# A change to a kernel

A Trainium2 kernel in Tile for eight cores. Each change is traced through the code before it is run; then its result is given, and at the end why.

## The inputs

From the reference program:

~~~python
D_MODEL = 1024
BATCH = 1
SEQ = 512
DEPTH = 2
MLA_HEADS = 8
MLA_Q_LORA = 256
MLA_KV_LORA = 128
MLA_NOPE = 64
MLA_ROPE = 32
MLA_V = 64
MLA_WIDTH = MLA_HEADS * MLA_V
DIFF_HEADS = 4
DIFF_HEAD_DIM = 64
DIFF_WIDTH = DIFF_HEADS * 2 * DIFF_HEAD_DIM
DIFF_ROT = DIFF_HEAD_DIM // 4
ROPE_THETA = 500000.0
Q_BLOCK = 128
DEEPNORM_ALPHA = (2 * DEPTH) ** 0.25
DEEPNORM_BETA = (8 * DEPTH) ** -0.25
LN_EPS = 1e-5
RMS_EPS = 1e-6
IN_SPLITS = (MLA_Q_LORA, MLA_KV_LORA, MLA_ROPE, MLA_WIDTH,
             DIFF_WIDTH, DIFF_WIDTH, DIFF_WIDTH, DIFF_WIDTH, 2 * D_MODEL)
IN_COLS = sum(IN_SPLITS)
kernel_name = "hybrid_mla_diffattn_gated_deepnorm"
_drawn_inputs = setup_float32
def setup_float32(seed: int = 0) -> dict:
    key = jax.random.key(0)
    ks = jax.random.split(key, 16)
    f32 = jnp.float32
    def nrm(k, shape, scale):
        return jax.random.normal(k, shape, f32) * scale
    return {
        "x": jax.random.normal(ks[0], (BATCH, SEQ, D_MODEL), f32),
        "w_in": nrm(ks[1], (DEPTH, D_MODEL, IN_COLS), D_MODEL ** -0.5),
        "g_q": 1.0 + nrm(ks[2], (DEPTH, MLA_Q_LORA), 0.02),
        "w_q_up": nrm(ks[3], (DEPTH, MLA_Q_LORA, MLA_HEADS * (MLA_NOPE + MLA_ROPE)), MLA_Q_LORA ** -0.5),
        "g_kv": 1.0 + nrm(ks[4], (DEPTH, MLA_KV_LORA), 0.02),
        "w_kv_up": nrm(ks[5], (DEPTH, MLA_KV_LORA, MLA_HEADS * (MLA_NOPE + MLA_V)), MLA_KV_LORA ** -0.5),
        "diff_lambda": nrm(ks[6], (DEPTH, 4, DIFF_HEAD_DIM), 0.1),
        "g_diff": 1.0 + nrm(ks[7], (DEPTH, 2 * DIFF_HEAD_DIM), 0.02),
        "w_branch_a": nrm(ks[8], (DEPTH, MLA_WIDTH, D_MODEL), MLA_WIDTH ** -0.5),
        "w_branch_b": nrm(ks[9], (DEPTH, DIFF_WIDTH, D_MODEL), DIFF_WIDTH ** -0.5),
        "b_merge": nrm(ks[10], (DEPTH, 2 * D_MODEL), 0.02),
        "w_out": nrm(ks[11], (DEPTH, D_MODEL, D_MODEL), D_MODEL ** -0.5 * DEEPNORM_BETA),
        "ln_gamma": 1.0 + nrm(ks[12], (DEPTH, D_MODEL), 0.02),
        "ln_beta": nrm(ks[13], (DEPTH, D_MODEL), 0.02),
    }
def setup_float32(seed=0):
    import zlib
    import numpy as np
    out = dict(_drawn_inputs(seed))
    spreads = {}
    factors = {'g_q': 8.0,
     'w_q_up': 3.677,
     'g_kv': 8.0,
     'w_kv_up': 3.32,
     'diff_lambda': 3.052,
     'g_diff': 8.0,
     'w_branch_a': 3.306,
     'b_merge': 8.0}
    for name, (base, spread) in spreads.items():
        noise = np.random.default_rng([zlib.crc32(name.encode()), seed]).standard_normal(out[name].shape)
        drawn = base * np.exp(spread * noise) if base else spread * noise
        out[name] = __import__('jax').numpy.asarray(drawn.astype(out[name].dtype))
    for name, factor in factors.items():
        out[name] = (out[name] * factor).astype(out[name].dtype)
    return out
def setup_inputs():
    return {k: jnp.asarray(v).astype(jnp.bfloat16) for k, v in setup_float32(0).items()}
~~~

## The kernel

This version passes the check below. Parts that the changes do not touch are left out, as marked.

~~~python
import math
import numpy as np
from concourse import mybir
import concourse.bass as bass
BF = mybir.dt.bfloat16
HF = mybir.dt.float16
F32 = mybir.dt.float32
AF = mybir.ActivationFunctionType
ALU = mybir.AluOpType
AX = mybir.AxisListType
ROPE_THETA = 500000.0
ALPHA = 4 ** 0.25
G8 = [list(range(8))]
DEPTH = 2
def input_shard_spec():
    c8 = ("core_a", "core_b", "hbm")
    return {
        "w_q_up": (None, None, c8),
        "w_kv_up": (None, None, c8),
    }
def _angles(half):
    inv = ROPE_THETA ** (-np.arange(half, dtype=np.float32) / np.float32(half))
    return np.arange(512, dtype=np.float32)[:, None] * inv.astype(np.float32)[None, :]
def _tables():
    ang = _angles(16)
# ... lines 26 to 49 left out
def place(ops, tiles, pools):
    LAT = {True: 0.08, False: 0.2}
    by = {o[0]: o for o in ops}
    succ = {o[0]: [] for o in ops}
    for o in ops:
        for d in o[3]:
            succ[d].append(o[0])
    rank = {}
    def tail(n):
        if n not in rank:
            rank[n] = by[n][2] + by[n][8] + max([tail(m) + LAT[by[m][1] == by[n][1]] for m in succ[n]], default=0.0)
        return rank[n]
    for o in ops:
        tail(o[0])
    users = {}
    for o in ops:
        for k in o[7]:
            users.setdefault(k, set()).add(o[0])
    end, free, held = {}, {}, {p: [] for p in pools}
    left = [o[0] for o in ops]
    while left:
        ready = []
        for n in left:
            o = by[n]
            if any(d not in end for d in o[3]):
                continue
            t = max([free.get(o[1], 0.0), o[5]] + [end[d] + by[d][8] + LAT[by[d][1] == o[1]] for d in o[3]])
            if o[6]:
                p = o[6][0]
                q = held[p][-pools[p][1]:]
                if len(q) == pools[p][1]:
                    if any(m not in end for m in users[q[0]]):
                        continue
                    t = max([t] + [end[m] + 0.1 for m in users[q[0]]])
            ready.append((t, -rank[n], n))
        assert ready, left
        ready.sort()
        t, r, n = ready[0]
        for t2, r2, n2 in ready[1:]:
            if by[n2][1] == by[n][1] and r2 < r and t2 < t + 0.6 * by[n][2]:
                t, r, n = t2, r2, n2
        o = by[n]
        if o[6]:
            tiles[o[6][1]] = (o[6][2] if len(o[6]) > 2 else pools[o[6][0]][0])()
            held[o[6][0]].append(o[6][1])
        o[4]()
        end[n] = free[o[1]] = t + o[2]
        left.remove(n)
def kernel(tc, ins, outs):
# ... lines 99 to 105 left out
    pair_d = nc.inline_tensor(pair_np, name="pair_d")
    import ml_dtypes
    idb_d = nc.inline_tensor(np.eye(128).astype(ml_dtypes.bfloat16), name="idb_d")
    pid = nc.sync.partition_id()
    hd = pid // 2
    w_in = ins["w_in"]
    with tc.sbuf_pool(name="const", bufs=1) as cp, \
# ... lines 113 to 116 left out
            tc.tile_pool(name="ps_s", bufs=4, space=bass.MemoryType.PSUM) as ps_s, \
            tc.tile_pool(name="ps_t", bufs=2, space=bass.MemoryType.PSUM) as ps_t, \
            tc.tile_pool(name="ps_a", bufs=2, space=bass.MemoryType.PSUM) as ps_a:
        def pS():
            return ps_s.tile([128, 512], F32, name="pS", tag="s")
        def pA():
            return ps_a.tile([128, 512], F32, name="pA", tag="a")
        def pT(dt=HF):
            return ps_t.tile([128, 1024], dt, name="pT", tag="t")
# ... lines 126 to 128 left out
        def ld(out, in_):
            if hold[0]:
                held.append((ld, out, in_))
                return None
            return nc.sync.dma_start(out=out, in_=in_)
        def cld(out, in_):
            if hold[0]:
                held.append((cld, out, in_))
                return None
            i = ld(out=out, in_=in_)
            if len(chain) >= DEPTH:
                tc.add_manual_dep(i.ins, chain[-DEPTH].ins.name, mybir.DependencyInfo(mybir.DependencyClass.Sync, mybir.DependencyReason.DATA), reason="paced load")
            chain.append(i)
            return i
        xall = cp.tile([128, 4, 1024], BF, name="xall", tag="big8")
        idb = cp.tile([128, 128], BF, name="idb")
        wc = wp.tile([128, 8, 512], BF, name="wc")
        nc.gpsimd.memset(wc[:, :, 416:512], 0.0)
        def load_c(l):
            for j in range(2):
                (cld if l else ld)(out=wc[:, 4 * j:4 * j + 4, 0:416], in_=w_in[l, j * 512:(j + 1) * 512, 0:416].rearrange("(k p) c -> p k c", p=128))
        def load_mla(l):
            w = wp.tile([128, 2, 96], BF, name=f"wqraw{l}")
            ld(out=w[:], in_=ins["w_q_up"][l, :, :].rearrange("(k p) c -> p k c", p=128))
            wkv = wp.tile([128, 128], BF, name=f"wkv{l}")
            ld(out=wkv[:], in_=ins["w_kv_up"][l, :, :])
            return w, wkv
        wqs = [wp.tile([128, 2, 128], BF, name=f"wq{l}") for l in range(2)]
        def prep_mla(l, after=None):
            w, wq = mraw[l][0], wqs[l]
            m_ = [nc.gpsimd.tensor_copy(out=wq[:, :, 0:96], in_=w[:]),
                  nc.gpsimd.tensor_scalar_mul(out=wq[:, :, 96:112], in0=w[:, :, 80:96], scalar1=-1.0),
                  nc.gpsimd.tensor_copy(out=wq[:, :, 112:128], in_=w[:, :, 64:80])]
            if after is not None:
                for i in m_:
                    tc.add_manual_dep(i.ins, after.ins.name, mybir.DependencyInfo(mybir.DependencyClass.NoSync, mybir.DependencyReason.SCHED_ONLY), reason="order")
        bases = (928, 1440, 1952, 2464)
        def load_d(l, j):
            w = wp.tile([128, 8, 128], BF, name=f"wd{j}", tag=f"wd{j}")
            cld(out=w[:], in_=w_in[l, :, bass.ds(hd * 128 + bases[j], 128)].rearrange("(k p) c -> p k c", p=128))
            return w
        def load_ga(l):
            wga = wp.tile([128, 8, 64], BF, name="wga", tag="wga")
            cld(out=wga[:], in_=w_in[l, :, bass.ds(pid * 64 + 416, 64)].rearrange("(k p) c -> p k c", p=128))
            return wga
        def load_gates(l):
            wg = wp.tile([128, 8, 256], BF, name="wg", tag="wg")
            for j in range(2):
                cld(out=wg[:, 4 * j:4 * j + 4, :], in_=w_in[l, j * 512:(j + 1) * 512, bass.ds(pid * 256 + 2976, 256)].rearrange("(k p) c -> p k c", p=128))
            return wg
        def load_branches(l):
            wbb = wp.tile([128, 4, 1024], BF, name="wbb", tag="wbb")
            for j in range(2):
                cld(out=wbb[:, 2 * j:2 * j + 2, :], in_=ins["w_branch_b"][l, j * 256:(j + 1) * 256, :].rearrange("(h v) c -> v h c", v=128))
            wba = wp.tile([128, 4, 1024], BF, name="wba", tag="wba")
            for j in range(2):
                cld(out=wba[:, 2 * j:2 * j + 2, :], in_=ins["w_branch_a"][l, j * 256:(j + 1) * 256, :].rearrange("(h v) c -> v h c", v=128))
            return wba, wbb
        def load_out(l):
            wo = wp2.tile([128, 8, 1024], BF, name="wo", tag="wo")
            for j in range(4):
                cld(out=wo[:, 2 * j:2 * j + 2, :], in_=ins["w_out"][l, j * 256:(j + 1) * 256, :].rearrange("(k p) c -> p k c", p=128))
            return wo
        load_c(0)
        cs = cp.tile([128, 2, 512], HF, name="cs")
        nc.gpsimd.memset(cs[:, 0, :], 1.0)
        nc.gpsimd.memset(cs[:, 1, :], 0.0)
        ld(out=idb[:], in_=idb_d[:, :])
        xo = cp.tile([128, 512], BF, name="xo")
        ld(out=xo[:], in_=ins["x"][0, bass.ds(pid * 64, 64), :].rearrange("t (h c) -> (t h) c", h=2))
        krt = cp.tile([128, 64], F32, name="krt")
        gqk = cp.tile([128, 2, 256], BF, name="gqk")
        nc.gpsimd.memset(gqk[64:128, :, 128:256], 0.0)
        for t in range(4):
            ld(out=xall[:, t, :], in_=ins["x"][0, t * 128:(t + 1) * 128, :])
            if t == 1:
                ld(out=krt[64:128, :], in_=kr_d[bass.ds(pid * 64, 64), :])
            if t == 2:
                ld(out=gqk[0:64, :, :].rearrange("p l c -> p (l c)"), in_=ins["g_q"][:, :].rearrange("l c -> (l c)").partition_broadcast(64))
        ld(out=gqk[64:128, :, 0:128], in_=ins["g_kv"][:, :].rearrange("l c -> (l c)").partition_broadcast(64).rearrange("p (l c) -> p l c", l=2))
        hmat = cp.tile([128, 4, 128], HF, name="hmat")
        ld(out=hmat[:], in_=hm_d[:, :, :])
        idh, perm = hmat[:, 0, :], hmat[:, 1, :]
        wd = [None] * 4
        wd[1] = load_d(0, 1)
        wd[0] = load_d(0, 0)
# ... lines 215 to 217 left out
        tm = cp.tile([128, 512], F32, name="tm")
        nc.gpsimd.memset(tm[0:64, :], 1.0 / math.sqrt(96.0))
        ld(out=tm[64:128, :], in_=tm_d[:, :])
        wga = load_ga(0)
        dl = cp.tile([128, 2, 4, 64], BF, name="dl")
        ld(out=dl[:], in_=ins["diff_lambda"][:, :, :].rearrange("l a d -> (l a d)").partition_broadcast(128))
        gdr = cp.tile([128, 2, 128], BF, name="gdr")
# ... lines 225 to 228 left out
        bmr = cp.tile([128, 2, 2], BF, name="bmr")
        for l in range(2):
            ld(out=bmr[:, l, :], in_=ins["b_merge"][l, bass.ds(pid * 256, 256)].rearrange("(j p) -> p j", p=128))
        wg = load_gates(0)
        mraw.append(load_mla(1))
        wba, wbb = load_branches(0)
        pmat = cp.tile([128, 2, 128], HF, name="pmat")
        ld(out=pmat[:], in_=pm_d[:, :, :])
        pair = cp.tile([128, 128], F32, name="pair")
        ld(out=pair[:], in_=pair_d[:, :])
        lng = cp.tile([128, 2, 2, 512], BF, name="lng")
# ... lines 240 to 243 left out
        hold[0] = False
        def release(after):
            chain.clear()
            for n, (fn, o, i) in enumerate(held[:-1]):
                i_ = (cld if n >= len(held) - 4 else nc.sync.dma_start)(out=o, in_=i)
                if n < 2:
                    tc.add_manual_dep(i_.ins, after.ins.name, mybir.DependencyInfo(mybir.DependencyClass.Sync, mybir.DependencyReason.DATA), reason="paced load")
        negh = cp.tile([128, 2], F32, name="negh")
        nc.gpsimd.memset(negh[:], -0.5)
        ybs = [cp.tile([128, 8, 64], HF, name=f"ybs{l}") for l in range(2)]
        for l in range(2):
            nc.gpsimd.memset(ybs[l][:], 0.0)
        yhl = [cp.tile([128, 2, 64], HF, name=f"yhl{t}") for t in range(4)]
        for t in range(4):
            nc.gpsimd.memset(yhl[t][:], 0.0)
        wz = cp.tile([128, 512], BF, name="wz")
        nc.vector.memset(wz[:], 0.0)
        def warm(T, n, w=512):
            for _ in range(n):
                nc.tensor.matmul(T[:, 0:w], lhsT=wz[:, 0:128], rhs=wz[:, 0:w], start=True, stop=True)
        order = tc.manual_schedule(engines={mybir.EngineType.PE, mybir.EngineType.DVE, mybir.EngineType.Activation})
        order.__enter__()
        pid_t = nc.tensor.partition_id()
        pid_v = nc.vector.partition_id()
        par_s = nc.scalar.partition_id() % 2
        par_v = pid_v % 2
        par_t = pid_t % 2
        C = pA()
        warm(C, 5)
        xTo0 = cp.tile([128, 8, 64], BF, name="xTo0")
        tp_ = pT(BF)
        for j in range(4):
            nc.tensor.transpose(tp_[:, j * 128:(j + 1) * 128], xo[:, j * 128:(j + 1) * 128], idb[:])
        nc.vector.tensor_copy(out=xTo0[:].rearrange("p (k h) f -> p k h f", h=2), in_=tp_[:, 0:512].rearrange("p (k f h) -> p k h f", k=4, h=2))
        xT = cp.tile([128, 8, 512], BF, name="xT0", tag="xTbig")
        def x_tr(T, t):
            for k in range(8):
                nc.tensor.transpose(T[:, k * 128:(k + 1) * 128], xall[:, t, k * 128:(k + 1) * 128], idb[:])
        def x_ev(T, t):
            iv = T[:].rearrange("p (k f) -> p k f", k=8)
            (nc.scalar.copy if t == 3 else nc.vector.tensor_copy)(out=xT[:, :, t * 128:(t + 1) * 128], in_=iv)
        def xt_tile():
            return ps_s.tile([128, 1024], BF, name="xt", tag="s")
# ... lines 287 to 291 left out
        def c_mm(C, lhs, wc, KO, i0, n):
            i = i0
            for k in range(8):
                for h in range(2):
                    nc.tensor.matmul(C[h * 64:(h + 1) * 64, 0:256], lhsT=lhs(k), rhs=wc[:, KO[k], h * 256:(h + 1) * 256], start=i == 0, stop=i == n - 1)
                i += 1
        colls, blocks = {}, {}
        def enter(key, outs_, n):
            blocks[key] = tc.collective(replica_groups=G8, shared_outs=[o[:] for o in outs_], sems=n, stream=key)
            colls[key] = blocks[key].__enter__()
        def close(key):
            blocks[key].__exit__(None, None, None)
        def a2a(dst, src, i):
            cc = colls["y"]
            inc = cc.remote_dma_broadcast_einops(dst, src, remote_sem=cc.sems[i], rearrange="R P S F -> S P R F")
            cc.wait_inc(cc.sems[i], inc, acquire=[dst])
        KT = [(k % 2) * 4 + k // 2 for k in range(8)]
        KO = list(range(8))
        c_mm(C, lambda k: xTo0[:, k, :], wc, KT, 0, 8)
        bmh = cp.tile([128, 2, 2], F32, name="bmh")
        lam_init = [0.8 - 0.6 * math.exp(-0.3 * i) for i in range(2)]
        lpr = cp.tile([128, 2, 2, 64], F32, name="lpr")
        dlv = dl[:].rearrange("p l (a b) d -> p l a b d", b=2)
        nlam = cp.tile([128, 2], F32, name="nlam")
        lsum = cp.tile([128, 4], F32, name="lsum")
        lexp = cp.tile([128, 4], F32, name="lexp")
        late, khi = {}, []
        vd_last = [None]
        def late_loads(after):
            chain.clear()
            late["wba"], late["wbb"] = load_branches(1)
            for i in range(2):
                tc.add_manual_dep(chain[i].ins, after.ins.name, mybir.DependencyInfo(mybir.DependencyClass.Sync, mybir.DependencyReason.DATA), reason="paced load")
            late["wo"] = load_out(1)
        for l in range(2):
            last = l == 1
            nv = 1 if last else 2
            junk = sp.tile([128, 512], F32, name="junk")
            wq_d, wk_d, wv_d, wgb = wd
            wkv = mraw[l][1]
            def xq(k, a=0, n=256):
                return xT[:, k, bass.ds(par_t * 256 + a, n)]
            ops = []
            def op(name, eng, dur, deps, fn, rel=0.0, alloc=None, uses=(), lat=0.0):
                ops.append((name, eng, dur, tuple(deps), fn, rel, alloc, tuple(uses), lat))
            PS = {}
            PM = 0.263
            YP = 128
            GD = HF if last else F32
            R = dict(q=8.2, kdb=0.0, qd=4.9, vd=10.3, ga=11.0, gb=12.5, gm=14.0) if l == 0 else dict(q=0.0, kdb=0.0, qd=0.0, vd=0.0, ga=0.0, gb=0.0, gm=0.0)
            qk = sp.tile([128, 768], HF, name="qk")
            qkc = sp.tile([128, 768], HF, name="qkc")
            qks = sp.tile([128, 768], HF, name="qks")
            qkr = sp.tile([128, 768], HF, name="qkr")
            ds = [sp.tile([128, 2], F32, name=f"ds{u}") for u in range(2)]
            rs = [sp.tile([128, 1], F32, name=f"rs{t}") for t in range(4)]
            rr = [sp.tile([128, 1], F32, name=f"rr{t}") for t in range(4)]
            gts = [sp.tile([128, 8, 64], GD, name=f"gts{l}{j}") for j in range(2)]
            gtg = [sp.tile([128, 8, 64], GD, name=f"gtg{l}{j}") for j in range(2)]
            ob = [sp.tile([128, 128], F32, name=f"ob{u}") for u in range(2)]
            o2 = [sp.tile([128, 128], F32, name=f"o2{u}") for u in range(2)]
            dr = [sp.tile([128, 2], F32, name=f"dr{u}") for u in range(2)]
            obm = [sp.tile([128, 1], F32, name=f"obm{u}") for u in range(2)]
            obr = [sp.tile([128, 1], F32, name=f"obr{u}") for u in range(2)]
            yb = [sp.tile([128, 128], HF, name=f"yb{u}") for u in range(2)]
            gsab = sp.tile([128, 512], F32, name="gsab")
            th = sp.tile([128, 512], F32, name="th")
            VD = sp.tile([128, 4, 128], HF, name="VD")
            V = sp.tile([128, 2, 256], HF, name="V")
            kh = sp.tile([128, 512], HF, name="kh")
            qh = sp.tile([128, 512], HF, name="qh")
            kl = sp.tile([128, 512], HF, name="kl")
            qf = sp.tile([128, 512], F32, name="qf")
            ql = sp.tile([128, 512], HF, name="ql")
            yas = sp.tile([YP, 8, 64], HF, name=f"yas{l}")
            yag = cp.tile([YP, 8, 64], HF, name=f"yag{l}")
            ybg = cp.tile([128, 8, 64], HF, name="ybg", tag="ybg")
            cg = sp.tile([128, 2, 2, 2, 512], HF, name="cg")
            mm_ = nc.tensor.matmul
            qs = bass.ds(par_v * 256, 256)
            ms = [sp.tile([128, 1], F32, name="ms")]
            rstd = sp.tile([128, 1], F32, name="rstd")
            ra = sp.tile([128, 32], F32, name="ra")
            rb = sp.tile([128, 32], F32, name="rb")
            cl = sp.tile([128, 256], F32, name="cl")
            chl = sp.tile([128, 2, 256], HF, name="chl")
            csend = sp.tile([128, 8, 64], HF, name="csend")
            def f():
                nc.scalar.activation(out=junk[0:64, 0:256], in_=C[0:64, 0:256], func=AF.Square, scale=1.0 / 16.0, accum_out=ms[0][0:64, :])
                nc.scalar.activation(out=junk[64:128, 0:128], in_=C[64:128, 0:128], func=AF.Square, scale=1.0 / math.sqrt(128.0), accum_out=ms[0][64:128, :])
            op("csq", "A", 0.6, [], f)
            def f():
                nc.gpsimd.tensor_scalar_add(out=rstd[:], in0=ms[0][:], scalar1=1e-6)
                pw.append(nc.gpsimd.tensor_tensor(out=rstd[:], in0=rstd[:], in1=negh[:, 0:1], op=ALU.pow))
            pw = []
            op("crs", "G", 0.8, ["csq"], f)
            def f():
                nc.vector.tensor_mul(out=ra[64:128, :], in0=C[64:128, 128:160], in1=krt[64:128, 0:32])
                nc.vector.tensor_mul(out=rb[64:128, 0:16], in0=C[64:128, 144:160], in1=krt[64:128, 32:48])
                nc.vector.tensor_mul(out=rb[64:128, 16:32], in0=C[64:128, 128:144], in1=krt[64:128, 48:64])
            op("ckr", "D", 0.3, ["csq"], f)
            def f():
                nc.vector.scalar_tensor_tensor(out=cl[:], in0=C[:, 0:256], scalar=rstd[:], in1=gqk[:, l, :], op0=ALU.mult, op1=ALU.mult)
                nc.vector.tensor_add(out=cl[64:128, 192:224], in0=ra[64:128, :], in1=rb[64:128, :])
                nc.vector.tensor_add(out=cl[64:128, 224:256], in0=ra[64:128, :], in1=rb[64:128, :])
                nc.vector.tensor_copy(out=chl[:, 0, :], in_=cl[:])
                nc.vector.tensor_sub(out=chl[:, 1, :], in0=cl[:], in1=chl[:, 0, :])
            op("ccl", "D", 1.55, ["crs", "ckr"], f)
            def f():
                for s in range(2):
                    for j in range(2):
                        o = (s * 2 + j) * 128
                        nc.tensor.transpose(PS["ct"][:, o:o + 128], chl[:, s, j * 128:(j + 1) * 128], idh)
            op("ctr", "P", 0.3, ["ccl"], f, alloc=("t", "ct"), uses=["ct"])
            def f():
                cs_i = nc.vector.tensor_copy(out=csend[:], in_=PS["ct"][:, 0:512].rearrange("p (k f) -> p k f", k=8))
                cc = colls["c"]
                inc = cc.remote_dma_broadcast_einops(cg[:].rearrange("p s j g (r f) -> p (s j g) r f", r=8), csend[:], remote_sem=cc.sems[0], repeat="R p k f -> S p k R f")
                cc.wait_inc(cc.sems[0], inc, acquire=[cg[:]])
                close("c")
                enter("y", [yag, ybg] + gtg, 4)
                if l == 0:
                    release(cs_i)
            op("cg", "D", 0.35, ["ctr"], f, uses=["ct"], lat=5.2)
            def f():
                for k in range(4):
                    mm_(PS["KD"][:], lhsT=wk_d[:, KO[k], :], rhs=xT[:, k, :], start=k == 0, stop=False)
            if l == 0:
                for t in range(1, 4):
                    op(f"xt{t}", "P", 0.5, [f"xt{t - 1}"] if t > 1 else [], lambda t=t: x_tr(PS[f"xt{t}"], t), rel=(0.0, 0.0, 0.5, 1.5)[t], alloc=("s", f"xt{t}", xt_tile), uses=[f"xt{t}"])
                    op(f"xc{t}", "A" if t == 3 else "D", 0.95 if t == 3 else 0.6, [f"xt{t}"], lambda t=t: x_ev(PS[f"xt{t}"], t), uses=[f"xt{t}"])
                op("kw", "P", 0.6, ["xt3"], lambda: warm(PS["KD"], 2), rel=2.0, alloc=("s", "KD"), uses=["KD"])
# ... lines 424 to 427 left out
            def f():
                for k in range(4, 8):
                    mm_(PS["KD"][:], lhsT=wk_d[:, KO[k], :], rhs=xT[:, k, :], start=False, stop=k == 7)
            op("kdb", "P", 4 * PM, ["kda"], f, rel=R["kdb"], uses=["KD"])
            op("kde", "A", 0.5, ["kdb"], lambda: nc.scalar.copy(out=qk[:, 256:768], in_=PS["KD"][:]), uses=["KD"])
            def f():
                for k in range(8):
                    mm_(PS["QD"][:, 0:256], lhsT=wq_d[:, KO[k], :], rhs=xq(k), start=k == 0, stop=k == 7)
            op("qd", "P", 4.2 * PM, ["kdb"], f, rel=R["qd"], alloc=("s", "QD"), uses=["QD"])
            op("qde", "D", 0.35, ["qd"], lambda: nc.vector.tensor_scalar_mul(out=qk[:, 0:256], in0=PS["QD"][:, 0:256], scalar1=0.125), uses=["QD"])
            op("rk", "P", PM, ["kde"], lambda: mm_(PS["RK"][:], lhsT=perm, rhs=qk[:, 256:768], start=True, stop=True), alloc=("s", "RK"), uses=["RK"])
            op("rq", "P", PM / 2, ["qde"], lambda: mm_(PS["RQ"][:, 0:256], lhsT=perm, rhs=qk[:, 0:256], start=True, stop=True), alloc=("s", "RQ"), uses=["RQ"])
            op("kc", "D", 0.35, ["kde"], lambda: nc.vector.tensor_mul(out=qkc[:, 256:768], in0=qk[:, 256:768], in1=cs[:, 0, :]))
            op("qc", "D", 0.2, ["qde"], lambda: nc.vector.tensor_mul(out=qkc[:, 0:256], in0=qk[:, 0:256], in1=cs[:, 0, qs]))
# ... lines 442 to 445 left out
            for t in range(4):
                def f(t=t):
                    for k in range(8):
                        vd_last[0] = mm_(PS["VD"][:, t * 128:(t + 1) * 128], lhsT=xT[:, k, t * 128:(t + 1) * 128], rhs=wv_d[:, KO[k], :], start=k == 0, stop=k == 7)
                    if l == 1 and t == 2:
                        late_loads(vd_last[0])
                op(f"vd{t}", "P", 0.53, [f"vd{t - 1}"] if t else ["kdb"], f, rel=R["vd"], alloc=("a", "VD") if t == 0 else None, uses=["VD"])
            op("vde", "A", 0.5, ["vd3"], lambda: nc.scalar.copy(out=VD[:], in_=PS["VD"][:].rearrange("p (t v) -> p t v", t=4)), uses=["VD"])
            for t in range(4):
                def f(t=t):
                    for k in range(8):
                        mm_(PS["G"][:, t * 64:(t + 1) * 64], lhsT=xT[:, k, t * 128:(t + 1) * 128], rhs=wga[:, KO[k], :], start=k == 0, stop=k == 7)
                op(f"ga{t}", "P", 0.3, [f"ga{t - 1}"] if t else ["vd0"], f, rel=R["ga"], alloc=("a", "G") if t == 0 else None, uses=["G"])
            for u in range(2):
                def f(u=u):
                    for k in range(8):
                        mm_(PS["G"][:, 256 + u * 128:256 + (u + 1) * 128], lhsT=xq(k, u * 128, 128), rhs=wgb[:, KO[k], :], start=k == 0, stop=k == 7)
                op(f"gb{u}", "P", 0.53, ["ga3" if u == 0 else "gb0"], f, rel=R["gb"], uses=["G"])
            op("gth", "A", 0.5, ["gb1"], lambda: nc.scalar.activation(out=th[:], in_=PS["G"][:], func=AF.Tanh, scale=0.5), uses=["G"])
            op("gs", "D", 0.6, ["gth"], lambda: nc.vector.scalar_tensor_tensor(out=gsab[:], in0=th[:], scalar=1.0, in1=PS["G"][:], op0=ALU.add, op1=ALU.mult), uses=["G"])
            gsb = sp.tile([128, 256], F32, name="gsb")
            def f():
                for u in range(2):
                    nc.gpsimd.tensor_mul(out=gsb[:, u * 128:(u + 1) * 128], in0=gsab[:, 256 + u * 128:256 + (u + 1) * 128], in1=gdr[:, l, :])
            op("gsb", "G", 0.85, ["gs"] + (["lam1"] if l == 0 else []), f)
            def soft_ops(n, sdep, rs_ap, out_key, ev):
                st_ = {}
                def f1():
                    st_["nm"] = pp.tile([128, 1], F32, name="nm", tag="nm")
                    nc.vector.reduce_max(st_["nm"][:], PS[n][:], axis=AX.X, negate=True)
                def f2():
                    st_["P"] = pp.tile([128, 512], HF, name="P", tag="P")
                    nc.scalar.activation(out=st_["P"][:], in_=PS[n][:], func=AF.Exp, bias=st_["nm"][:], accum_out=rs_ap)
                def f3():
                    for k in range(4):
                        nc.tensor.transpose(PS["T" + n][:, k * 128:(k + 1) * 128], st_["P"][:, k * 128:(k + 1) * 128], idh)
                def f4():
                    st_["PT"] = pp.tile([128, 4, 128], HF, name="PT", tag="PT")
                    iv = PS["T" + n][:, 0:512].rearrange("p (k f) -> p k f", k=4)
                    if ev == "A":
                        nc.scalar.copy(out=st_["PT"][:], in_=iv)
                    else:
                        nc.vector.tensor_copy(out=st_["PT"][:], in_=iv)
                op("x" + n, "D", 0.6, [sdep], f1, uses=[n])
                op("e" + n, "A", 0.67, ["x" + n], f2, uses=[n])
                op("t" + n, "P", 0.26, ["e" + n], f3, alloc=("t", "T" + n), uses=["T" + n])
                op(out_key, ev, 0.5 if ev == "A" else 0.35, ["t" + n], f4, uses=["T" + n])
                return st_
            sdst = []
            for u in range(2):
                for m in range(2):
                    n = f"S{u}{m}"
                    def f(u=u, m=m, n=n):
                        ml_ = slice(m * 64, (m + 1) * 64)
                        mm_(PS[n][:], lhsT=qkr[ml_, u * 128:(u + 1) * 128], rhs=qkr[ml_, 256:768], start=True, stop=True)
                    op("m" + n, "P", PM, ["ka", "qa"] + (["mS00"] if n != "S00" else []), f, alloc=("s", n), uses=[n])
                    st_ = soft_ops(n, "m" + n, ds[u][:, m:m + 1], "p" + n, "D")
                    def f(u=u, m=m, st_=st_):
                        o = u * 256 + m * 128
                        for k in range(4):
                            mm_(PS[f"OD{u}"][:, o:o + 128], lhsT=st_["PT"][:, k, :], rhs=VD[:, k, :], start=k == 0, stop=k == 3)
                    op(f"v{n}", "P", 0.26, ["p" + n, "vde"] + ([f"v{sdst[-1]}"] if m else ["ga0"]), f, alloc=(("a", "s")[u], f"OD{u}") if not m else None, uses=[f"OD{u}"])
                    sdst.append(n)
            def f():
                i = 0
                for s in range(2):
                    for j in range(2):
                        mm_(PS["Q"][:], lhsT=wq[:, j, :], rhs=cg[:, s, j, 0, :], start=i == 0, stop=i == 3)
                        i += 1
            op("q", "P", 4 * PM, ["cg", "wqp"], f, rel=R["q"], alloc=("s", "Q"), uses=["Q"])
            def f():
                for s in range(2):
                    mm_(PS["K"][0:64, :], lhsT=wkv[:, 0:64], rhs=cg[:, s, 0, 1, :], start=s == 0, stop=s == 1)
            op("k", "P", 2 * PM, ["q"], f, alloc=("s", "K"), uses=["K"])
            def f():
                for t in range(4):
                    for s in range(nv):
                        mm_(PS["VO"][:, t * 64:(t + 1) * 64], lhsT=cg[:, s, 0, 1, t * 128:(t + 1) * 128], rhs=wkv[:, 64:128], start=s == 0, stop=s == nv - 1)
            op("v", "P", 0.3, ["k"], f, alloc=("s", "VO"), uses=["VO"])
            op("khr", "G", 0.6, ["cg"], lambda: nc.gpsimd.tensor_copy(out=kh[64:128, :], in_=cg[64:128, 0, 1, 1, :]), rel=R["q"])
            if last:
                op("qh", "D", 0.6, ["q"], lambda: nc.vector.tensor_mul(out=qh[:], in0=PS["Q"][:], in1=tm[:]), uses=["Q"])
                op("kh", "A", 0.5, ["k"], lambda: nc.scalar.copy(out=kh[0:64, :], in_=PS["K"][0:64, :]), uses=["K"])
                sdeps = ["qh", "kh", "khr"]
            else:
# ... lines 531 to 533 left out
                op("kl", "D", 0.6, ["kh"], lambda: nc.vector.tensor_sub(out=kl[0:64, :], in0=PS["K"][0:64, :], in1=kh[0:64, :]), uses=["K"])
                op("klr", "G", 0.6, ["khr"], lambda: khi.append(nc.gpsimd.tensor_copy(out=kl[64:128, :], in_=cg[64:128, 1, 1, 1, :])))
                op("ql", "D", 0.6, ["qh"], lambda: nc.vector.tensor_sub(out=ql[:], in0=qf[:], in1=qh[:]))
                sdeps = ["qh", "kh", "khr", "kl", "klr", "ql"]
            def f():
                nc.scalar.copy(out=V[:, 0, :], in_=PS["VO"][:, 0:256])
# ... lines 540 to 542 left out
            for t in range(4):
                n = f"M{t}"
                def f(t=t, n=n):
                    sl = slice(t * 128, (t + 1) * 128)
                    mm_(PS[n][:], lhsT=qh[:, sl], rhs=kh[:], start=True, stop=last)
                    if not last:
                        mm_(PS[n][:], lhsT=qh[:, sl], rhs=kl[:], start=False, stop=False)
                        mm_(PS[n][:], lhsT=ql[:, sl], rhs=kh[:], start=False, stop=True)
                op("m" + n, "P", PM if last else 3 * PM, sdeps, f, alloc=("s", n), uses=[n])
                st_ = soft_ops(n, "m" + n, rs[t][:], "p" + n, "A" if t == 3 else "D")
                def f(t=t, st_=st_):
                    i = 0
                    for k in range(4):
                        for s in range(nv):
                            mm_(PS[f"O{t % 2}"][:, t * 64:(t + 1) * 64], lhsT=st_["PT"][:, k, :], rhs=V[:, s, k * 64:(k + 1) * 64], start=i == 0, stop=i == 4 * nv - 1)
                            i += 1
                op("v" + n, "P", 0.13 * nv, ["p" + n, "vh" if last else "vl"] + ([f"y{t - 2}"] if t > 1 else []), f, alloc=("s", f"O{t}") if t < 2 else None, uses=[f"O{t % 2}"])
                def f(t=t):
                    Ot = PS[f"O{t % 2}"][:, t * 64:(t + 1) * 64]
                    nc.vector.scalar_tensor_tensor(out=yhl[t][:, bass.ds(par_v, 1), :].rearrange("p o v -> p (o v)"), in0=Ot, scalar=rr[t][:], in1=gsab[:, t * 64:(t + 1) * 64], op0=ALU.mult, op1=ALU.mult)
                op(f"r{n}", "D", 0.08, ["e" + n], lambda t=t: nc.vector.reciprocal(rr[t][:], rs[t][:]))
                op(f"y{t}", "D", 0.2, ["v" + n, "gs", f"r{n}"], f, uses=[f"O{t % 2}"])
            for h in range(2):
                def f(h=h):
                    for t in (2 * h, 2 * h + 1):
                        nc.tensor.transpose(PS["ya"][0:YP, t * 128:(t + 1) * 128], yhl[t][:].rearrange("p o v -> p (o v)"), idh)
                op(f"yt{h}", "P", 0.14, ["y0", "y1", "pM3"] if h == 0 else ["y2", "y3", "yt0"], f, alloc=("t", "ya") if h == 0 else None, uses=["ya"])
            op("ye0", "A", 0.27, ["yt0"], lambda: nc.scalar.copy(out=yas[:, 0:4, :], in_=PS["ya"][0:YP, 0:256].rearrange("p (s f) -> p s f", s=4)), uses=["ya"])
            def f():
                nc.vector.tensor_copy(out=yas[:, 4:8, :], in_=PS["ya"][0:YP, 256:512].rearrange("p (s f) -> p s f", s=4))
                a2a(yag[:], yas[:], 0)
            op("ye1", "D", 0.2, ["yt1", "ye0"], f, uses=["ya"], lat=5.0)
            for u in range(2):
                def f(u=u):
                    nc.vector.reciprocal(dr[u][:], ds[u][:])
                    nc.vector.tensor_scalar_mul(out=dr[u][:, 1:2], in0=dr[u][:, 1:2], scalar1=nlam[:, l:l + 1])
# ... lines 579 to 582 left out
                def f(u=u):
                    nc.gpsimd.tensor_scalar(out=obr[u][:], in0=obm[u][:], scalar1=1e-5, scalar2=(1.0 - lam_init[l]) ** -2, op0=ALU.add, op1=ALU.mult)
                    nc.gpsimd.tensor_tensor(out=obr[u][:], in0=obr[u][:], in1=negh[:, 0:1], op=ALU.pow)
                op(f"or{u}", "G", 0.85, [f"oq{u}"], f)
                op(f"yb{u}", "D", 0.27, [f"or{u}", "gsb"], lambda u=u: nc.vector.scalar_tensor_tensor(out=yb[u][:], in0=ob[u][:], scalar=obr[u][:], in1=gsb[:, u * 128:(u + 1) * 128], op0=ALU.mult, op1=ALU.mult))
            def f():
                for u in range(2):
                    nc.tensor.transpose(PS["yb"][:, u * 128:(u + 1) * 128], yb[u][:], idh)
            op("ybt", "P", 0.14, ["yb0", "yb1"], f, alloc=("t", "yb"), uses=["yb"])
            def f():
                ye = nc.scalar.copy(out=ybs[l][:, bass.ds(par_s * 4, 4), :], in_=PS["yb"][:, 0:256].rearrange("p (s f) -> p s f", s=4))
                a2a(ybg[:], ybs[l][:], 1)
                if l == 0:
                    i_ = nc.sync.dma_start(out=held[-1][1], in_=held[-1][2])
                    tc.add_manual_dep(i_.ins, ye.ins.name, mybir.DependencyInfo(mybir.DependencyClass.Sync, mybir.DependencyReason.DATA), reason="paced load")
            op("ybe", "A", 0.3, ["ybt"], f, uses=["yb"], lat=4.0)
            for j in range(2):
                for q_ in range(4):
                    def f(j=j, q_=q_):
                        for k in (2 * q_, 2 * q_ + 1):
                            mm_(PS[f"GM{j}"][:], lhsT=wg[:, KO[k], j * 128:(j + 1) * 128], rhs=xT[:, k, :], start=k == 0, stop=k == 7)
                    prev = [f"gm{j}{q_ - 1}"] if q_ else (["yt1", "gm03"] if j else ["k"])
                    op(f"gm{j}{q_}", "P", 2 * PM, prev, f, rel=R["gm"], alloc=("s", f"GM{j}") if q_ == 0 else None, uses=[f"GM{j}"])
                def f(j=j):
                    nc.scalar.activation(out=gts[j][:], in_=PS[f"GM{j}"][:].rearrange("p (s f) -> p s f", s=8), func=AF.Tanh, scale=0.5, bias=bmh[:, l, j:j + 1])
                    a2a(gtg[j][:], gts[j][:], 2 + j)
                op(f"gt{j}", "A", 0.57, [f"gm{j}3"] + (["lam1"] if l == 0 else []), f, uses=[f"GM{j}"], lat=0.0 if j == 0 else 2.0)
            wq = wqs[l]
            if l == 0:
                op("wqp", "G", 0.7, ["crs"], lambda: prep_mla(0, pw[0]), rel=4.5)
                def f():
                    for i in range(2):
                        m_ = nc.gpsimd.tensor_mul(out=lpr[:, i], in0=dlv[:, i, :, 0, :], in1=dlv[:, i, :, 1, :])
                        tc.add_manual_dep(m_.ins, khi[0].ins.name, mybir.DependencyInfo(mybir.DependencyClass.NoSync, mybir.DependencyReason.SCHED_ONLY), reason="order")
                op("lam0", "G", 0.8, ["klr"], f, rel=17.0)
                def f():
                    m_ = nc.gpsimd.tensor_scalar_mul(out=bmh[:], in0=bmr[:], scalar1=0.5)
                    tc.add_manual_dep(m_.ins, khi[0].ins.name, mybir.DependencyInfo(mybir.DependencyClass.NoSync, mybir.DependencyReason.SCHED_ONLY), reason="order")
                    prep_mla(1, khi[0])
                op("lam1", "G", 2.0, ["lam0"], f)
                def f():
                    nc.vector.reduce_sum(lsum[:], lpr[:].rearrange("p l a d -> p (l a) d"), axis=AX.X)
                    nc.scalar.activation(out=lexp[:], in_=lsum[:], func=AF.Exp)
                    for i in range(2):
                        nc.vector.tensor_sub(out=nlam[:, i:i + 1], in0=lexp[:, 2 * i + 1:2 * i + 2], in1=lexp[:, 2 * i:2 * i + 1])
                        nc.vector.tensor_scalar_add(out=nlam[:, i:i + 1], in0=nlam[:, i:i + 1], scalar1=-lam_init[i])
                op("lam", "D", 1.0, ["lam0"], f)
            else:
                op("wqp", "G", 0.0, [], lambda: None)
                op("lam", "D", 0.0, [], lambda: None)
            enter("c", [cg], 1)
            place(ops, PS, {"s": (pS, 4), "t": (pT, 2), "a": (pA, 2)})
            close("y")
            if last:
                og = cp.tile([128, 8, 512], BF, name="og", tag="big8")
                enter("o", [og], 1)
            else:
                xT = cp.tile([128, 8, 512], HF, name="xT1", tag="xT1")
                enter("x", [xT], 1)
            if l == 1:
                wba, wbb, wo = late["wba"], late["wbb"], late["wo"]
            SPLIT = 384
            OUT = [pA(), pA()]
            cols = [slice(0, SPLIT), slice(SPLIT, 512)]
            wid = [SPLIT, 512 - SPLIT]
            for b in range(2):
                o_ = OUT[b][:, 0:wid[b]]
# ... lines 650 to 656 left out
            mb = sp.tile([128, 2, 4, 64], F32, name="mb")
            ma = sp.tile([128, 2, 4, 64], F32, name="ma")
            mh = [sp.tile([128, 4, 64], HF, name=f"mh{b}") for b in range(2)]
            ZA = [None, None]
            yap = sp.tile([128, 4, 64], HF, name="yap")
            ybo = sp.tile([128, 4, 64], HF, name="ybo")
            ZB = [pS(), pS()]
            warm(ZB[0], 2)
            yav = yag[:].rearrange("p (q o) f -> p q o f", o=2)
            nc.vector.tensor_add(out=yap[:], in0=yav[:, :, 0, :], in1=yav[:, :, 1, :])
            nc.vector.tensor_copy(out=ybo[:], in_=ybg[:].rearrange("p (h q) f -> p h q f", q=2)[:, :, bass.ds(pid_v // 4, 1), :].rearrange("p h q f -> p h (q f)"))
            for b in range(2):
                ZA[b] = pS()
                for d in range(4):
                    c0 = (2 * d + b) * 128
                    for r in range(4):
                        i_ = nc.tensor.matmul(ZA[b][:, d * 64:(d + 1) * 64], lhsT=wba[:, r, c0:c0 + 128], rhs=yap[:, r, :], start=r == 0, stop=r == 3)
                if b == 0:
                    za_i = i_
            for b in range(2):
                for d in range(4):
                    c0 = (2 * d + b) * 128
                    for h in range(4):
                        nc.tensor.matmul(ZB[b][:, d * 64:(d + 1) * 64], lhsT=wbb[:, h, c0:c0 + 128], rhs=ybo[:, h, :], start=h == 0, stop=h == 3)
            if l == 0:
                chain.clear()
                load_c(1)
                for i in range(2):
                    tc.add_manual_dep(chain[i].ins, za_i.ins.name, mybir.DependencyInfo(mybir.DependencyClass.Sync, mybir.DependencyReason.DATA), reason="paced load")
                wd1 = [None] * 4
                for j in (1, 0):
                    wd1[j] = load_d(1, j)
# ... lines 689 to 693 left out
            st = [sp.tile([128, 2], F32, name=f"st{b}") for b in range(2)]
            def out_mm(b, o):
                for r in range(4):
                    for h in range(2):
                        c0 = h * 512 + (SPLIT if b else 0)
                        nc.tensor.matmul(OUT[b][h * 64:(h + 1) * 64, 0:wid[b]], lhsT=mh[o][:, r, :], rhs=wo[:, 2 * r + o, c0:c0 + wid[b]], start=False, stop=o == 1 and r == 3)
            out_mm(0, 0)
            out_mm(1, 0)
            SP = pS()
            W = pS()
# ... lines 704 to 710 left out
            mu = sp.tile([128, 1], F32, name="mu")
            mu2 = sp.tile([128, 1], F32, name="mu2")
            var = sp.tile([128, 1], F32, name="var")
            nc.vector.tensor_copy(out=mu[:], in_=SP[:, 0:1])
            nc.vector.tensor_mul(out=mu2[:], in0=mu[:], in1=mu[:])
            nc.vector.scalar_tensor_tensor(out=var[:], in0=SP[:, 1:2], scalar=16e-5, in1=mu2[:], op0=ALU.add, op1=ALU.subtract)
            warm(W, 0 if last else 4)
            rst = sp.tile([128, 1], F32, name="rst")
            nc.gpsimd.tensor_tensor(out=rst[:], in0=var[:], in1=negh[:, 0:1], op=ALU.pow)
            zc = sp.tile([128, 512], F32, name="zc")
            for b in range(2):
                nc.vector.scalar_tensor_tensor(out=zc[:, cols[b]], in0=OUT[b][:, 0:wid[b]], scalar=mu[:], in1=lng[:, l, 0, cols[b]], op0=ALU.subtract, op1=ALU.mult)
            halves = [slice(0, 256), slice(256, 512)]
            if last:
                xf = sp.tile([128, 512], BF, name="xf")
                nc.vector.scalar_tensor_tensor(out=xf[:], in0=zc[:], scalar=rst[:], in1=lng[:, l, 1, :], op0=ALU.mult, op1=ALU.add)
                cc = colls["o"]
                inc = cc.remote_dma_broadcast_einops(og[:], xf[:], remote_sem=cc.sems[0], repeat="R p f -> S p R f")
                cc.wait_inc(cc.sems[0], inc, acquire=[og[:]])
                close("o")
                ov = outs[0][0, :, :].rearrange("(r t) d -> t r d", t=64)
                for h in range(2):
                    (nc.sync if h == 0 else nc.scalar).dma_start(out=ov[:, :, h * 512:(h + 1) * 512], in_=og[h * 64:(h + 1) * 64, :, :])
            else:
                x1h = cp.tile([128, 512], HF, name="x1h")
                x1 = sp.tile([128, 512], F32, name="x1")
                x1l = cp.tile([128, 512], HF, name="x1l")
                xTown = [cp.tile([128, 8, 64], HF, name=f"xTo1{s}") for s in range(2)]
                for b, hs in enumerate(halves):
                    tx = pT()
                    nc.vector.scalar_tensor_tensor(out=x1h[:, hs], in0=zc[:, hs], scalar=rst[:], in1=lng[:, l, 1, hs], op0=ALU.mult, op1=ALU.add)
# ... lines 742 to 744 left out
                    xc_i = nc.scalar.copy(out=xTown[0][:, ksl, :], in_=tx[:, 0:256].rearrange("p (k f) -> p k f", k=4))
                cc = colls["x"]
                inc = cc.remote_dma_broadcast_einops(xT[:].rearrange("p k (r f) -> p k r f", r=8), xTown[0][:], remote_sem=cc.sems[0], repeat="R p k f -> S p k R f")
                cc.wait_inc(cc.sems[0], inc, acquire=[xT[:]])
                close("x")
                chain.clear()
# ... lines 751 to 754 left out
                for i in range(2):
                    tc.add_manual_dep(chain[i].ins, xc_i.ins.name, mybir.DependencyInfo(mybir.DependencyClass.Sync, mybir.DependencyReason.DATA), reason="paced load")
                C = pA()
                KO = KT
                nc.vector.scalar_tensor_tensor(out=x1[:], in0=zc[:], scalar=rst[:], in1=lng[:, l, 1, :], op0=ALU.mult, op1=ALU.add)
                nc.vector.tensor_sub(out=x1l[:], in0=x1[:], in1=x1h[:])
                warm(C, 1)
                c_mm(C, lambda k: xTown[0][:, k, :], wc, KO, 0, 16)
                tx = pT()
                for j in range(4):
                    nc.tensor.transpose(tx[:, j * 128:(j + 1) * 128], x1l[:, j * 128:(j + 1) * 128], idh)
                nc.scalar.copy(out=xTown[1][:], in_=tx[:, 0:512].rearrange("p (k f) -> p k f", k=8))
                c_mm(C, lambda k: xTown[1][:, k, :], wc, KO, 8, 16)
                wd, wga, wg = wd1, wga1, wg1
        order.__exit__(None, None, None)
~~~

## The check

Each version is built for the chip and then run in the instruction-level simulator with its race detector on. The run must end, and the outputs must be finite and agree with the reference within bounds. A version can fail by a data race, a semaphore race, a deadlock, NaN or inf, wrong values, a read of memory that it has not written, or a refusal by the build. The simulator fills memory that was never written with NaN and refuses most reads of bytes that still belong to an earlier tile. Tile gives a tile its slot at its first write; tiles of one tag take their slots in the order in which the code first writes them, while other ready work may be reordered; a deadlock over slots is found when the kernel is built.

## Change 1, to the kernel above

~~~diff
--- before.py
+++ after.py
@@ -2,6 +2,7 @@
 import numpy as np
 from concourse import mybir
 import concourse.bass as bass
+from concourse.replica_groups import PhysicalAddress, get_dma_mask_from_physical, logical_to_physical_core_id
 BF = mybir.dt.bfloat16
 HF = mybir.dt.float16
 F32 = mybir.dt.float32
@@ -597,16 +598,16 @@
                     tc.add_manual_dep(i_.ins, ye.ins.name, mybir.DependencyInfo(mybir.DependencyClass.Sync, mybir.DependencyReason.DATA), reason="paced load")
             op("ybe", "A", 0.3, ["ybt"], f, uses=["yb"], lat=4.0)
             for j in range(2):
-                for q_ in range(4):
+                for q_ in range(8):
                     def f(j=j, q_=q_):
-                        for k in (2 * q_, 2 * q_ + 1):
+                        for k in (q_,):
                             mm_(PS[f"GM{j}"][:], lhsT=wg[:, KO[k], j * 128:(j + 1) * 128], rhs=xT[:, k, :], start=k == 0, stop=k == 7)
-                    prev = [f"gm{j}{q_ - 1}"] if q_ else (["yt1", "gm03"] if j else ["k"])
-                    op(f"gm{j}{q_}", "P", 2 * PM, prev, f, rel=R["gm"], alloc=("s", f"GM{j}") if q_ == 0 else None, uses=[f"GM{j}"])
+                    prev = [f"gm{j}{q_ - 1}"] if q_ else (["yt1", "gm07"] if j else ["k"])
+                    op(f"gm{j}{q_}", "P", PM, prev, f, rel=R["gm"], alloc=("s", f"GM{j}") if q_ == 0 else None, uses=[f"GM{j}"])
                 def f(j=j):
                     nc.scalar.activation(out=gts[j][:], in_=PS[f"GM{j}"][:].rearrange("p (s f) -> p s f", s=8), func=AF.Tanh, scale=0.5, bias=bmh[:, l, j:j + 1])
                     a2a(gtg[j][:], gts[j][:], 2 + j)
-                op(f"gt{j}", "A", 0.57, [f"gm{j}3"] + (["lam1"] if l == 0 else []), f, uses=[f"GM{j}"], lat=0.0 if j == 0 else 2.0)
+                op(f"gt{j}", "A", 0.57, [f"gm{j}7"] + (["lam1"] if l == 0 else []), f, uses=[f"GM{j}"], lat=0.0 if j == 0 else 2.0)
             wq = wqs[l]
             if l == 0:
                 op("wqp", "G", 0.7, ["crs"], lambda: prep_mla(0, pw[0]), rel=4.5)
@@ -673,7 +674,6 @@
                         i_ = nc.tensor.matmul(ZA[b][:, d * 64:(d + 1) * 64], lhsT=wba[:, r, c0:c0 + 128], rhs=yap[:, r, :], start=r == 0, stop=r == 3)
                 if b == 0:
                     za_i = i_
-            for b in range(2):
                 for d in range(4):
                     c0 = (2 * d + b) * 128
                     for h in range(4):
@@ -724,9 +724,17 @@
             if last:
                 xf = sp.tile([128, 512], BF, name="xf")
                 nc.vector.scalar_tensor_tensor(out=xf[:], in0=zc[:], scalar=rst[:], in1=lng[:, l, 1, :], op0=ALU.mult, op1=ALU.add)
+                order.__exit__(None, None, None)
                 cc = colls["o"]
-                inc = cc.remote_dma_broadcast_einops(og[:], xf[:], remote_sem=cc.sems[0], repeat="R p f -> S p R f")
-                cc.wait_inc(cc.sems[0], inc, acquire=[og[:]])
+                for arm in tc.SwitchCoreId([mybir.EngineType.Pool], n=128):
+                    rank = arm.logical % 8
+                    chip = arm.logical - rank
+                    phys = [logical_to_physical_core_id(chip + r, 0) for r in range(8)]
+                    to = PhysicalAddress.from_phys(phys[0], node_id=0)
+                    mask = [get_dma_mask_from_physical(p, phys[0]) for p in phys]
+                    cc.remote_dma(og[:, rank, :], xf[:], remote_sem=cc.sems[0], pid=int(to.pnc), routing_id=int(to.rid), dma_engine_mask=mask[rank])
+                    if rank == 0:
+                        cc.wait_inc(cc.sems[0], sum(bin(m).count("1") for m in mask), acquire=[og[:]])
                 close("o")
                 ov = outs[0][0, :, :].rearrange("(r t) d -> t r d", t=64)
                 for h in range(2):
@@ -766,4 +774,3 @@
                 nc.scalar.copy(out=xTown[1][:], in_=tx[:, 0:512].rearrange("p (k f) -> p k f", k=8))
                 c_mm(C, lambda k: xTown[1][:, k, :], wc, KO, 8, 16)
                 wd, wga, wg = wd1, wga1, wg1
-        order.__exit__(None, None, None)
~~~

### Trace

1. The diff, in order.
 - The import adds `PhysicalAddress`, `get_dma_mask_from_physical` and `logical_to_physical_core_id`.
 - The gate products `gm{j}{q_}` go from four ops of two matmuls to eight of one. They touch PSUM tiles `GM0` and `GM1` of tag "s", and the names `gm07` and `gm{j}7`.
 - The second `for b in range(2):` goes, so the `ZB[b]` products follow the `ZA[b]` products inside one loop over `b`. These are four "s" tiles.
 - In the last layer, `order.__exit__` moves before the output exchange. The broadcast of `xf` into `og` becomes a `SwitchCoreId` on Pool with `remote_dma`, a mask per rank, and a wait only under `if rank == 0`. `og` is [128, 8, 512] BF, tag "big8"; the semaphore is `cc.sems[0]` of block "o".
 - The trailing `order.__exit__` is removed.

2. Gate matmuls. For j=0, q_=0 gives k=0 with `start=k == 0` true; q_=3 gives k=3 with both flags false; q_=7 gives k=7 with `stop=k == 7` true. Every k from 0 to 7 is visited once, with `wg[:, KO[k], ...]` and `xT[:, k, :]` as before. Does another matmul between two of these damage the sum? The Trainium skill's PSUM page says a first matmul clears the written bits of its own 2 KiB bank only. `GM0` is [128, 512] F32, which is 2048 bytes, a whole bank, so interleaved work lands elsewhere.

3. Names and closures. `prev` for q_=0, j=1 is `["yt1", "gm07"]`, and `gm07` now exists as the last op of j=0. `gt{j}` depends on `gm{j}7`. The function `f` binds `j=j, q_=q_`. Nothing printed still names `gm03` as an end of chain. The users of `GM0` are gm00 to gm07 and gt0, so the slot is not handed on before the activation.

4. Can the finer ops leave `place` with no ready op? The suspicious chain is `O0`, whose users include `vM2` and `y2`: `M2` must get its "s" slot before four later allocations force a wait on `O0`. The chain of `GM0` depends only on `k` and on itself, and ends in `gt0`, which needs at most `lam1`, a Pool op. It therefore never waits on an "s" allocation. `GM1` needs `yt1`, which comes after `y2` and `y3`, so it cannot stand between `O0` and `M2`. Of the two, only `GM0` could shift there. `vM0` needs `pM0`, while `mM2` needs only `sdeps` and a slot, so `M2` normally precedes or closely follows `O0`. The greedy times cannot be replayed in full with lines left out; a bad order is possible but not shown.

5. The order of the merge loop. Before the change, first writes in tag "s" were `ZB[0]` by `warm(ZB[0], 2)`, then `ZA[0]`, `ZA[1]`, `ZB[1]`. Now the sequence is `ZB[0]` by warm, `ZA[0]`, `ZB[0]` products, `ZA[1]`, `ZB[1]`. The first-write order is the same, in four slots. The operand `ybo` is written by `nc.vector.tensor_copy(out=ybo[:], ...)` above both loops, so the PE only waits for it earlier. `za_i` is still the last `ZA[0]` matmul, used after the loop. The consumers of these tiles are in left-out lines after this point, and all four tiles are complete by then. This hunk keeps its values.

6. The schedule exit. `last` is true only for l = 1, so the exit runs once, and nothing of the printed loop body follows for PE, DVE or Activation except the scalar `dma_start` of the output. That DMA reads `og` and can be ordered through `og`. The exit falls between `enter("o", ...)` and `close("o")`, which is not nested order; the printed code does not show whether the builder objects.

7. Who sends what to whom? In each arm `phys` lists eight cores and `to = PhysicalAddress.from_phys(phys[0], node_id=0)`. The call is `cc.remote_dma(og[:, rank, :], xf[:], ..., pid=int(to.pnc), routing_id=int(to.rid), ...)`. For rank 0 the target is core 0, block `og[:, 0, :]`; for rank 3 it is core 0, block `og[:, 3, :]`; for rank 7 it is core 0, block `og[:, 7, :]`. Shapes agree: [128, 512] BF on both sides. The eight blocks are disjoint and fill core 0's `og`. The removed line had `repeat="R p f -> S p R f"`, which gave every core all eight blocks.

8. The wait on core 0. `cc.wait_inc(cc.sems[0], sum(bin(m).count("1") for m in mask), acquire=[og[:]])` waits for one increment per mask bit over all eight senders. The Trainium skill's DMA page says each participating engine's last write raises the semaphore after its data, and that only the full count means all has landed. The sum over all masks asks for the full count if each mask bit gives one increment. The code prints nothing against that. On core 0, then, `og` is complete before its reader.

9. Cores 1 to 7. Is any byte of their own `og` written? Their arm executes one `remote_dma`, aimed at core 0, and no core has an arm aimed at another target. `wait_inc` is not executed there. So on core 3, for example, `og` receives nothing from anyone.

10. Does anything on those cores read it? After the switch, outside any arm, stands `(nc.sync if h == 0 else nc.scalar).dma_start(out=ov[:, :, h * 512:(h + 1) * 512], in_=og[h * 64:(h + 1) * 64, :, :])`. It is not conditional on rank, so core 3 reads partitions 0–63 and 64–127 of its `og`, all 8 × 512 columns, and stores them in its output.

11. What do those bytes hold? `og` has tag "big8" in pool `cp` with `bufs=1`, the tag of `xall` ([128, 4, 1024] BF, 8192 bytes per partition, equal to 8 × 512 × 2). On cores 1 to 7 the slot still holds the x rows loaded into `xall` in layer 0. The simulator refuses most reads of bytes that still belong to an earlier tile, and no write under the name `og` took them over there. If the bytes were instead cleared when `og` was claimed, the read would find unwritten memory. Both are the same kind of fault.

12. Could this be harmless? It could be if only core 0's output counts and the memory check does not reach the other cores' output DMAs, or if Tile treats the statically traced write of `og` as taking over the slot on all cores. The printed lines show neither. Gathering to one core looks intended, but the stores on the other seven were left in place.

13. Weighing: the gate split and the loop merge hold on the printed lines, apart from the unreplayed greedy order of step 4. The gather is complete for core 0. The fault met on every schedule is the unconditional store of `og` on cores 1 to 7, whose bytes nobody wrote under that name. The forecast is a refused read there, with a pass possible if those cores' stores go unexamined.

Verdict before the run: it reads memory that it has not written, or goes out of bounds (chance of passing: 40 in 100).

### Result

The version read memory that it had not written, or went out of bounds.

~~~text
concourse.bass_interp.WorkerFailure: Worker process crashed during simulation: 2 (exit code 1), 3 (exit code 1), 4 (exit code 1), 5 (exit code 1), 6 (exit code 1), 7 (exit code 1)
Worker 2 raised RuntimeError: Attempt to read data for sbuf tensor og_1419 (id: 228) accessed memory that's potentially conflicting with
- xall_120 (line 144, id: 6)
(The other workers' errors are in this exception's `raised`, and on stderr.)
~~~

## Trying a fix

Steps 9 to 11 found this fault: worker 2 names `og_1419` over `xall_120`, both of tag "big8". The list holds workers 2 to 7; other workers' errors are not shown. The store must run only where the gather lands, rank 0, which keeps the gather.

~~~diff
--- before.py
+++ after.py
@@ -738,6 +738,8 @@
                 close("o")
                 ov = outs[0][0, :, :].rearrange("(r t) d -> t r d", t=64)
-                for h in range(2):
-                    (nc.sync if h == 0 else nc.scalar).dma_start(out=ov[:, :, h * 512:(h + 1) * 512], in_=og[h * 64:(h + 1) * 64, :, :])
+                for arm in tc.SwitchCoreId([mybir.EngineType.Activation], n=128):
+                    if arm.logical % 8 == 0:
+                        for h in range(2):
+                            nc.scalar.dma_start(out=ov[:, :, h * 512:(h + 1) * 512], in_=og[h * 64:(h + 1) * 64, :, :])
             else:
                 x1h = cp.tile([128, 512], HF, name="x1h")
~~~

Only rank 0 now reads `og`, and a read after the first switch waits for the largest announced count, so all eight blocks have landed. Cores 1 to 7 execute no read of the tile. The new risk is that they store no output: if the check compares every core's output, wrong values or NaN follow. A second risk is a switch on Activation with seven empty arms. Chance of passing: 57 in 100.

The patched version was refused by the build.

~~~text
ValueError: tc.Switch: instruction I-3247 in arm block tile_context_88_test_kernel_switch_I-1718_b127 runs on engine SP, outside the dispatch set Activation — the engine would bypass the arms and this work would never execute. Add SP to the index dict, or move the work out of the Switch.
~~~

### A second try, on top of the first

The run shows that the first patch fell short at the build. The message names `I-3247` on SP inside an arm block of a switch whose dispatch set is Activation. The patch printed only `nc.scalar.dma_start` there, so the SP instruction is likely one that the builder adds. The first fault was therefore never tested. Its root is `to = PhysicalAddress.from_phys(phys[0], node_id=0)`: all eight blocks go to core 0, while every core stores `og`. A repair must either confine the stores, whose other outputs may be compared, or fill `og` on every core. The latter needs no second switch: each rank sends its block to `phys[d]` for d from 0 to 7, with the mask of that pair, and each rank announces the sum of its incoming masks. Explicit sends in Pool arms stay; the single target goes.

~~~diff
--- before.py
+++ after.py
@@ -731,15 +731,13 @@
                     chip = arm.logical - rank
                     phys = [logical_to_physical_core_id(chip + r, 0) for r in range(8)]
-                    to = PhysicalAddress.from_phys(phys[0], node_id=0)
-                    mask = [get_dma_mask_from_physical(p, phys[0]) for p in phys]
-                    cc.remote_dma(og[:, rank, :], xf[:], remote_sem=cc.sems[0], pid=int(to.pnc), routing_id=int(to.rid), dma_engine_mask=mask[rank])
-                    if rank == 0:
-                        cc.wait_inc(cc.sems[0], sum(bin(m).count("1") for m in mask), acquire=[og[:]])
+                    for d in range(8):
+                        to = PhysicalAddress.from_phys(phys[d], node_id=0)
+                        cc.remote_dma(og[:, rank, :], xf[:], remote_sem=cc.sems[0], pid=int(to.pnc), routing_id=int(to.rid), dma_engine_mask=get_dma_mask_from_physical(phys[rank], phys[d]))
+                    mask = [get_dma_mask_from_physical(p, phys[rank]) for p in phys]
+                    cc.wait_inc(cc.sems[0], sum(bin(m).count("1") for m in mask), acquire=[og[:]])
                 close("o")
                 ov = outs[0][0, :, :].rearrange("(r t) d -> t r d", t=64)
-                for arm in tc.SwitchCoreId([mybir.EngineType.Activation], n=128):
-                    if arm.logical % 8 == 0:
-                        for h in range(2):
-                            nc.scalar.dma_start(out=ov[:, :, h * 512:(h + 1) * 512], in_=og[h * 64:(h + 1) * 64, :, :])
+                for h in range(2):
+                    (nc.sync if h == 0 else nc.scalar).dma_start(out=ov[:, :, h * 512:(h + 1) * 512], in_=og[h * 64:(h + 1) * 64, :, :])
             else:
                 x1h = cp.tile([128, 512], HF, name="x1h")
~~~

Each core now receives eight disjoint blocks of [128, 512], which fill its `og`, and its stores wait for the count of the incoming masks. The refused switch is gone, so the form that built before returns. The new risk lies in 64 sends instead of 8: a mask or route toward a core other than `phys[0]` has not been run, and a wrong count would end in a deadlock or a semaphore race. Chance of passing: 60 in 100.

The patched version passed the check.

The run bears out the cause: each core's `og` is filled before its stores, so the patch cures the fault. It gives up the gather to one core. Whether the check compares the outputs of cores 1 to 7 stays open; the patched version was not run on a chip. Try 1's "must run only where the gather lands" is too wide: filling `og` on every core is another repair. Its "seven empty arms" is false: with `n=128`, 112 arms were empty.

## Why change 1 failed

The rule comes from the stated check: most reads are refused when their bytes still belong to an earlier tile, and the read by these stores was one of them. Before the change the broadcast with `repeat="R p f -> S p R f"` protected the two stores: it filled `og` on all eight cores, and `acquire=[og[:]]` held each core's stores for its count. On a chip the failing version's other cores would store old x bytes (not run); whether anything uses those outputs is not printed.

The trace in hindsight. Steps 7 and 9 to 11 decided it, and the cause was right. A false statement: step 4, "It therefore never waits on an "s" allocation"; `gm00` itself has `alloc=("s", f"GM{j}")`, so `GM0` does wait for a slot, and its predecessor `k` allocates one too. Step 8 also errs in saying that `cc.wait_inc` itself waits: it only declares the count, and it is core 0's later store of `og` that waits for it, so the step's conclusion stands. Neither slip bore on the result. The result settles part of step 12's doubt: the memory check reaches the other cores' stores, and the traced write of `og` did not make the bytes there count as written under the name `og`. The printed error shows the fault on worker 2 alone; workers 3 to 7 also crashed, but their errors are not printed, and worker 1 is not in the list. The failing version got past the build, which settles step 4's question of `place` having no ready op and step 6's about the early exit. Step 5 rested partly on left-out consumers; the patched version passed with the gate split, the merged loop and the early exit in place, though no run tested any of them alone.

To carry over. When a broadcast to all cores becomes a gather to one, check on every other core which unconditional reads of the destination remain, and whether those bytes were written there under the tile's own name; with a shared tag they may still belong to an earlier tile.
